# A change to a kernel

A Trainium2 kernel in Tile. Each change is traced through the code before it is run; then its result is given, and at the end why.

## The inputs

From the reference program:

~~~python
D_MODEL = 1024
BATCH = 1
SEQ = 1024
DEPTH = 2
N_MIXERS = 2
N_HEADS = 16
HEAD_DIM = D_MODEL // N_HEADS
CONV_WIDTH = 3
BRANCHES = ((128, 1), (512, 4), (2048, 16))
NUM_BUCKETS = 32
MAX_DISTANCE = 2048
D_FF = ((8 * D_MODEL // 3 + 255) // 256) * 256
EPS = 1e-6
NEG_INF = -1e30
kernel_name = "hybrid_shortconv_dilated_attn_swiglu"
_drawn_inputs = setup_inputs
def setup_inputs(seed: int = 0) -> dict:
    key = jax.random.key(seed)
    ks = jax.random.split(key, 14)
    n_conv = (DEPTH + 1) // 2
    n_attn = DEPTH // 2
    f32 = jnp.float32
    nrm = lambda k, shape, scale: jax.random.normal(k, shape, f32) * scale
    return {
        "x": nrm(ks[0], (BATCH, SEQ, D_MODEL), 1.0),
        "mix_norm": 1.0 + nrm(ks[1], (DEPTH, D_MODEL), 0.05),
        "ffn_norm": 1.0 + nrm(ks[2], (DEPTH, D_MODEL), 0.05),
        "final_norm": 1.0 + nrm(ks[3], (D_MODEL,), 0.05),
        "conv_w_in": nrm(ks[4], (n_conv, D_MODEL, 3 * D_MODEL), D_MODEL ** -0.5),
        "conv_kernel": nrm(ks[5], (n_conv, CONV_WIDTH, D_MODEL), CONV_WIDTH ** -0.5),
        "conv_w_out": nrm(ks[6], (n_conv, D_MODEL, D_MODEL), D_MODEL ** -0.5),
        "attn_w_qkv": nrm(ks[7], (n_attn, D_MODEL, 3 * D_MODEL), D_MODEL ** -0.5),
        "attn_w_out": nrm(ks[8], (n_attn, D_MODEL, D_MODEL), D_MODEL ** -0.5),
        "rel_bias": nrm(ks[9], (NUM_BUCKETS, N_HEADS), 0.2),
        "ffn_w_gate": nrm(ks[10], (DEPTH, D_MODEL, D_FF), D_MODEL ** -0.5),
        "ffn_w_up": nrm(ks[11], (DEPTH, D_MODEL, D_FF), D_MODEL ** -0.5),
        "ffn_w_down": nrm(ks[12], (DEPTH, D_FF, D_MODEL), D_FF ** -0.5),
    }
def setup_inputs(seed=0):
    import zlib
    import numpy as np
    out = dict(_drawn_inputs(seed))
    spreads = {}
    factors = {'rel_bias': 3.245}
    for name, (base, spread) in spreads.items():
        noise = np.random.default_rng([zlib.crc32(name.encode()), seed]).standard_normal(out[name].shape)
        drawn = base * np.exp(spread * noise) if base else spread * noise
        out[name] = __import__('jax').numpy.asarray(drawn.astype(out[name].dtype))
    for name, factor in factors.items():
        out[name] = (out[name] * factor).astype(out[name].dtype)
    return out
~~~

## The kernel

This version passes the check below. Parts that the changes do not touch are left out, as marked.

~~~python
import math
from itertools import chain
from contextlib import ExitStack
import numpy as np
import concourse.bass as bass
import concourse.tile as tile
from concourse import bass_isa, mybir
from concourse._compat import with_exitstack
F32 = mybir.dt.float32
F32R = mybir.dt.float32r
AF = mybir.ActivationFunctionType
ALU = mybir.AluOpType
PSUM = bass.MemoryType.PSUM
DRAM = bass.MemoryType.DRAM
S = 1024
D = 1024
DF = 2816
H = 16
KT = D // 128
FT = DF // 128
HALF = 512
NPAIR = H // 2
# ... lines 23 to 26 left out
WINOGRAD = (1, 2, 6, 5, 7, 3, 4)
DEEP, DEEPER = (2, 4), 10
WARM = 10
def paired(pairs, chunk, tiles):
    order = [f for c in range(0, pairs, chunk) for a in range(2) for f in range(2 * c + a, 2 * (c + chunk), 2)]
# ... lines 32 to 43 stand in the diff
N1, N2 = A1 * E1, A2 * E2
L1 = 15 * A1 + 16
L2 = 3 * A2 + 64
G0 = N1
G3 = G0 + N2
# ... lines 49 to 70 left out
def view(t, off, dims):
    return bass.AP(tensor=t.tensor, offset=t.offset + off, ap=[t.ap[0]] + [list(d) for d in dims])
@with_exitstack
def trunk(ctx: ExitStack, tc: tile.TileContext, x, gains_in, cwi, ck, cwo, wqkv, wo, relb,
# ... lines 75 to 79 left out
    dram = ctx.enter_context(tc.tile_pool(name="dram", bufs=1, space=DRAM))
    ctx.enter_context(tc.manual_schedule())
    def page(name, dt=F32):
        return pages.tile([128, 1024], dt, name=name, tag="page", bufs=PAGES)
    scope = {}
    def half_page(name, dt=F32):
        return scope["pool"].tile([128, 512], dt, name=name, tag="half", bufs=scope["halves"])
    def bank():
        return psum.tile([128, 512], F32, name="bank", tag="bank")
    def half(h):
        return slice(h * HALF, (h + 1) * HALF)
# ... lines 91 to 98 left out
    def split(src, dst=None, eng=nc.vector):
        w = src.shape[1]
        if dst is None:
            if w <= HALF:
                t = page("w", F32R)
                dst = t[:, :w], t[:, HALF:HALF + w]
            else:
                dst = page("w_hi", F32R)[:, :w], page("w_lo", F32R)[:, :w]
        hi, lo = dst
        nc.scalar.activation(hi, src, AF.Copy)
        eng.tensor_tensor(out=lo, in0=src, in1=hi, op=ALU.subtract)
        return hi, lo
    raw_src, raw_tile, raw_state = [], {}, [0]
    ops, made, op_state = [], {}, [0, 0]
# ... lines 113 to 119 left out
    def get_raw(i, ahead=2):
        load_raw(i + ahead)
        return raw_tile[i]
    def ensure(upto):
        while op_state[0] < min(upto + 1, len(ops)):
            key = ops[op_state[0] + 1][0] if op_state[0] + 1 < len(ops) else None
            if key in sums_of:
                sums_of.pop(key)()
            made[op_state[0]] = ops[op_state[0]][1]()
            op_state[0] += 1
    def take(key, ahead=1):
# ... lines 131 to 135 left out
    def add_slab(key, src):
        i = len(raw_src)
        raw_src.append(src)
        ops.append((key, lambda: split(get_raw(i)[:, :src.shape[1]])))
    def add_pair(u, rows, w, eng, upto, low=()):
# ... lines 141 to 158 left out
        def part(m):
# ... lines 160 to 167 left out
    def add_deep(unit, key, u, rows, upto):
# ... lines 169 to 183 left out
        def part(i):
# ... lines 185 to 189 left out
        def early(op):
# ... lines 191 to 201 left out
    def unit_order(nu, conv):
        order = [(0, 1), (1, 1), (0, 2), (1, 2), (2, 1), (2, 2), (3, 1)]
        if conv:
            order += [(3, 2), (4, 1), (4, 2)] + [(u, m) for m in (6, 7, 5, 4) for u in (0, 1)]
            order += [(2, 6), (0, 3), (2, 7), (1, 3), (2, 5), (3, 6), (2, 4), (3, 5), (3, 7), (2, 3), (3, 4), (3, 3)]
        else:
            order += [(3, 2)] + [(u, m) for m in (6, 7, 4, 5) for u in (0, 1)]
            order += [(2, 6), (0, 3), (1, 3), (2, 5), (2, 7)]
            order += [(3, 6), (2, 4), (2, 3), (3, 5), (3, 7), (4, 1), (3, 4), (3, 3)]
            for u in range(4, nu, 2):
                order += [(u, 6), (u, 5), (u, 7), (u + 1, 1), (u, 3), (u + 1, 6), (u + 1, 5), (u + 1, 7)]
                deep = [(u + 1, DEEPER + i) for i in DEEP_ORDER]
                order += deep[:4] + [(u + 1, 3), deep[4]] + [(u + 2, 1)] * (u + 2 < nu) + deep[5:]
            return order
        for u in range(4, nu - 1):
            order += [(u, 6), (u, 5), (u, 7), (u + 1, 1), (u + 1, 2), (u, 4), (u, 3)]
# ... lines 218 to 233 stand in the diff
                ahead.update({m: 6 if u < 5 else 2 * u + 6 for m in (1, 2)})
            elif u < 4:
                a = ((2, 5), (3, 7), (4, 7), (4, 9))[u]
                ahead = {m: a[m > 2] for m in WINOGRAD}
                if u == 2:
                    ahead[6] = 6
                if u < 2:
                    ahead = ({1: 2, 2: 3, 6: 4, 7: 5, 4: 5, 5: 5, 3: 5}, {1: 3, 2: 4, 6: 5, 7: 5, 4: 6, 5: 6, 3: 7})[u]
            elif u % 2:
                ahead = {m: 2 * u + 1 for m in WINOGRAD}
            else:
                ahead = {m: 2 * u + a for m, a in {1: 0 if u > 4 else 3, 6: 1, 5: 2, 7: 3, 3: 3}.items()}
            units.append(add_pair((key, u), [base + r for r in rows], HALF,
# ... lines 247 to 257 stand in the diff
            for n in range(0, KT, 4):
                r = len(raw_src)
                raw_src.extend(w[n + b][:, cols] for b in range(4))
                two = [add_pair((key, c, n + b), (r + b, r + b + 1), chunk * 128,
                                nc.vector,
                                lambda m, r=r: r + (3, 3, 6, 6, 4, 4, 5)[m - 1],
                                (1, 2, 6) if key == CONV and n == 0 else ()) for b in (0, 2)]
                ops.extend(t[m] for m in WINOGRAD for t in two)
        if key == CONV:
            for n in range(KT):
                add_slab(("co", 0, n), w[n][:, :CO * 128])
        for n in range(KT):
            add_slab(last + (n,), w[n][:, CO * 128 if key == CONV else pairs * 256:])
    def add_ffn(i):
        add_units(i, FT, lambda u, n: (wg, wu)[u % 2][i][u - u % 2 + n])
        add_down(i, wd[i], FFN_PAIRS, FFN_CHUNK, ("d", i))
# ... lines 274 to 285 stand in the diff
    add_ffn(1)
    def product(w, ks, acts, banks):
        whi, wlo = w
        n = len(ks)
        for i, k in enumerate(ks):
            ahi, alo = acts[k]
            a = slice(i * 128, (i + 1) * 128)
            first, last = i == 0, i == n - 1
            for (c0, c1), b in banks.items():
                s = slice(c0, c1)
                b = b[:, :c1 - c0]
                nc.tensor.matmul(b, whi[:, a], ahi[:, s], start=first, stop=False)
                nc.tensor.matmul(b, whi[:, a], alo[:, s], start=False, stop=False)
                nc.tensor.matmul(b, wlo[:, a], ahi[:, s], start=False, stop=last)
            yield
    def run(*gens):
        for _ in zip(*gens):
            pass
        for g in gens:
            for _ in g:
                pass
    HALVES = ((0, HALF), (HALF, S))
# ... lines 308 to 313 left out
    X = [None] * KT
    class Norm:
        def __init__(self, gi):
            self.g = gi
            self.h = {}
            self.acc = self.rstd = None
            self.put_off = None
        def flush(self):
            if self.put_off:
                self.put_off()
            self.put_off = None
        def gain(self, k):
            return gains[:, self.g, k:k + 1]
        def square(self, k, c0=0, c1=S, eng=nc.vector):
            s = slice(c0, c1)
            if self.acc is None:
                self.acc = page("acc")
                self.rstd = page("rstd")
            acc = self.acc
            if k == 0:
                nc.scalar.activation(acc[:, s], X[k][:, s], AF.Square)
                self.flush()
                return
            sq = page("sq")
            nc.scalar.activation(sq[:, s], X[k][:, s], AF.Square)
            self.flush()
            self.put_off = lambda: eng.tensor_tensor(out=acc[:, s], in0=acc[:, s], in1=sq[:, s], op=ALU.add)
        def add(self, k):
            hi, lo = page("h_hi", F32R), page("h_lo", F32R)
            nc.scalar.activation(hi, X[k], AF.Identity, scale=self.gain(k))
            nc.vector.scalar_tensor_tensor(lo, X[k], self.gain(k), hi, op0=ALU.mult, op1=ALU.subtract)
            self.h[k] = (hi, lo)
            self.square(k)
        def chained(self, k, c0, c1, late):
# ... lines 348 to 353 left out
            to = half_page("sq") if k > 1 else self.odd if k else acc
            nc.scalar.activation(to, X[k][:, s], AF.Square)
            add = lambda t: nc.vector.tensor_tensor(out=acc, in0=acc, in1=t, op=ALU.add)
# ... lines 357 to 368 left out
            elif k < KT - 1:
                add = lambda t: nc.vector.tensor_tensor(out=self.rest, in0=self.rest, in1=t, op=ALU.add)
# ... lines 371 to 373 left out
        def stats(self, c0, c1):
# ... lines 375 to 401 left out
    def bias_tables():
# ... lines 403 to 411 left out
        for oh, (c0, c1) in zip(ohs, cols):
            w, g = c1 - c0, int(c0 >= G0)
            b = bank()
            nc.tensor.matmul(b[:H, :w], rel, oh[:NBUCKET + 1, :w], start=True, stop=True)
            nc.vector.tensor_copy(t[g][:H, c0 - g * G0:c1 - g * G0], b[:H, :w])
        c0 = N2 - 1 - (3 * A2 + 31 + 63)
        b2, b3 = t[1][:H, c0:c0 + 64], t[1][:H, N2:N2 + 64]
        d, m = half_page("d"), half_page("m")
        d, m = d[:H, :64], m[:H, :64]
        nc.vector.tensor_tensor(out=m, in0=b2, in1=b3, op=ALU.max)
        nc.vector.tensor_tensor(out=d, in0=b2, in1=b3, op=ALU.min)
        nc.vector.tensor_tensor(out=d, in0=d, in1=m, op=ALU.subtract)
        nc.scalar.activation(d, d, AF.Exp)
        nc.scalar.activation(d, d, AF.Ln, bias=1.0)
        nc.vector.tensor_tensor(out=b2, in0=m, in1=d, op=ALU.add)
        nc.gpsimd.dma_start(tables[:, 0:G0], t[0][:H, :G0])
# ... lines 428 to 434 stand in the diff
                          for q in range(pairs) for m in range(1, 8)}
            self.plain = {f: dram.tile([128, S], F32, name=f"plain_{key}_{f}") for f in range(2 * pairs, tiles)}
            self.st, self.quads, self.hid, self.deep = {}, {}, {}, {}
            self.banks = set()
            self.ahead, self.now = 2, 0
            self.slow = ((0, chunk - 1),)
        def page(self, m, k):
            p = page("b", F32R)
            self.b[m][k] = p[:, :HALF], p[:, HALF:]
            return self.b[m][k]
        def hi(self, m, k, t, eng=nc.vector):
            hi, lo = self.page(m, k)
            nc.scalar.activation(hi, t, AF.Copy)
            return lambda: eng.tensor_tensor(out=lo, in0=t, in1=hi, op=ALU.subtract)
        def mm(self, u, m, b, start=False, ahead=None):
            hi, lo = take(("m", (self.key,) + u, m), ahead or self.ahead)
# ... lines 451 to 460 left out
        def add(self, t, b):
            nc.vector.tensor_tensor(out=t, in0=t, in1=b, op=ALU.add)
            return t
        def bank(self):
            b = bank()
            self.banks.add(b.tensor.name)
            return b
        def fresh(self, v, name):
            return half_page(name) if v.tensor.name in self.banks else v
        def first(self, u):
            d = self.st[u]
            if "q" in d:
                self.add(d["u1"], d.pop("q"))
            return d["u1"]
        def products(self, filled, hooks={}):
            for n, (u, m) in enumerate(self.order):
# ... lines 477 to 483 stand in the diff
                if (u, m) in hooks:
                    hooks[u, m]()
                filled(n)
        def whole(self, u, m, d):
            if m == 1:
                d["p"] = self.bank()
            elif m in (2, 5):
# ... lines 491 to 494 left out
            if (u, m) == (0, 6):
                self.first(0)
            if m == 4:
                self.out(u, (1, 0), d.pop("p"))
            elif m == 3:
# ... lines 500 to 506 stand in the diff
        def shallow(self, u, m, d):
            if m == 1:
                d["p"] = self.bank()
            elif m == 5:
# ... lines 511 to 515 left out
            elif m == 3:
                self.out(u, (0, 1), self.add(d.pop("u2"), d.pop("r")))
            if m in (5, 7) and "u3" in d and "r" in d:
                t = half_page("c22")
                nc.vector.tensor_tensor(out=t, in0=d["u3"], in1=d["r"], op=ALU.add)
# ... lines 521 to 542 left out
        def deepen(self, m):
# ... lines 544 to 551 left out
            def parts(t, place):
                if place == "b":
                    to = [quarter(k, 1) for k in range(2)]
                else:
                    if place == "page":
                        w = page("t", F32R)
                        hi, lo = w[:, :HALF], w[:, HALF:]
                    else:
                        hi, lo = half_page("t", F32R), half_page("t", F32R)
                    to = [[x[:, k * 256:k * 256 + 256] for x in (hi, lo)] for k in range(2)]
# ... lines 562 to 615 left out
        def feed(self, c):
            tiles = None
            for m in WINOGRAD + (None,):
# ... lines 619 to 633 left out
                tiles, last = new, m
# ... lines 635 to 642 left out
        def down(self, c, n, feed):
            p, r = {}, {}
            def add(n, h, b):
                if c == 0 and (n, h) not in done:
                    if X[n] is None:
                        X[n] = page("x")
                    nc.scalar.activation(X[n][:, half(h)], b, AF.Copy)
                    done.add((n, h))
                else:
                    nc.vector.tensor_tensor(out=X[n][:, half(h)], in0=X[n][:, half(h)], in1=b, op=ALU.add)
            done = set()
# ... lines 654 to 668 left out
        def idle(self, n):
            pass
        def rest(self, m):
            pass
        def at(self, u, m):
            return self.base + self.order.index((u, m))
        def run(self, start, hooks={}):
            self.base = op_state[1]
            last = self.nu - 1
            def filled(n):
# ... lines 679 to 696 left out
            prep = []
# ... lines 698 to 708 left out
    class Conv(Strassen):
        def __init__(self, norm):
            super().__init__(CONV, norm, 3 * KT // 2, CONV_PAIRS, CONV_CHUNK, KT, x)
            self.c, self.g, self.y, self.waiting = {}, {}, {}, []
            self.ready = False
            self.low = self.halved(range(CO))
        def operand(self, m, k, n, t):
            hi, lo = self.page(m, k)
            nc.scalar.activation(hi, t, AF.Identity, scale=self.norm.gain(n))
            nc.vector.scalar_tensor_tensor(lo, t, self.norm.gain(n), hi, op0=ALU.mult, op1=ALU.subtract)
        def squares(self, *ns):
            norm = self.norm
            if norm.acc is None:
                norm.acc, norm.rstd, self.upper = page("acc"), page("rstd"), page("acc2")
            for n in ns:
                acc = self.upper if n > 3 else norm.acc
                if n % 4 == 0:
                    nc.scalar.activation(acc, X[n], AF.Square)
                else:
                    sq = page("sq")
# ... lines 729 to 742 stand in the diff
            lo = None
            for k in range(4):
                stt(t3[k], X[4 + k][:, b], gain(4 + k), t3[k], op0=ALU.mult, op1=ALU.subtract)
                stt(t2[k], X[k][:, a], gain(k), t3[k], op0=ALU.mult, op1=ALU.add)
                nxt = self.hi(6, k, t2[k])
# ... lines 748 to 754 left out
            los = [self.hi(7, k, t3[k]) for k in range(4)]
# ... lines 756 to 782 left out
        def conv(self, t, j, h):
# ... lines 784 to 796 left out
        def work(self, u, c, v):
            q, part = divmod(u, 3)
# ... lines 799 to 817 left out
        def step(self, upto):
            while self.waiting and (upto is None or upto > 0):
                cost = next(self.waiting[0], None)
                if cost is None:
                    self.waiting.pop(0)
                elif upto is not None:
                    if cost == 0:
                        return
                    upto -= cost
        def idle(self, n):
            if self.ready:
                self.step(2)
# ... lines 830 to 861 left out
        def out(self, u, c, v):
            self.waiting.append(self.work(u, c, v))
        def mix(self, group1):
            norm = self.norm
            prep = self.operands()
            stats = norm.stats(0, S)
            def start(n):
# ... lines 869 to 906 left out
                elif n == 18:
                    nc.vector.tensor_tensor(out=norm.acc, in0=norm.acc, in1=self.upper, op=ALU.add)
                    del self.upper
                elif n == 20:
                    self.ahead = 3
            def gather():
                next(stats)
            def spread():
                run(stats)
                nc.scalar.activation(norm.acc, norm.rstd, AF.Square)
                self.ready = True
            self.base = op_state[1]
            ensure(self.at(0, 1))
            next(prep)
# ... lines 921 to 926 stand in the diff
            self.f, self.xg, self.xd, self.gate, self.storing, self.silus = {}, {}, {}, {}, [], {}
        def scaled(self, n, h, t, x=None):
            rstd = self.norm.rstd[:, half(h)]
            if x is None:
                nc.vector.scalar_tensor_tensor(t, X[n][:, half(h)], self.norm.gain(n), rstd, op0=ALU.mult, op1=ALU.mult)
            else:
                nc.vector.tensor_tensor(out=t, in0=x, in1=rstd, op=ALU.mult)
            return t
        def first_half(self):
            lo = None
            for k in range(KT):
                t = self.scaled(k, 0, half_page("hcol"))
                self.f[k] = t
                nxt = self.hi(1 + k // 4, k % 4, t)
# ... lines 941 to 953 left out
        def second_half(self):
            tt = lambda out, a, b, op: nc.vector.tensor_tensor(out=out, in0=a, in1=b, op=op)
            rstd = self.norm.rstd[:, half(1)]
# ... lines 957 to 1011 left out
        def idle(self, n):
            for key in [k for k, (m, f) in self.silus.items() if m < n]:
                self.silus.pop(key)[1]()
            last = n + 1 == len(self.order)
            for _ in range(100 if last else 1):
                while self.storing and (last or self.storing[0][0] < n) and next(self.storing[0][1], self) is self:
                    self.storing.pop(0)
        def feed_forward(self, stats, last_step, after, final=None):
            prep = []
# ... lines 1021 to 1050 left out
    def by_columns(key, ks, acts, pieces, each, between, wide=4, ahead=1, added=lambda i, n: None):
# ... lines 1052 to 1068 left out
    spill = [dram.tile([128, 1024], F32, name=f"spill{n}") for n in range(KT)]
    def into_ffn(i, norm):
# ... lines 1071 to 1073 left out
        def step(k):
            next(pre[0], None)
            sw.gained(k)
# ... lines 1077 to 1109 left out
        def last_step():
            run(pre[0])
            norm.flush()
        return sw, group1, norm.stats(HALF, S), last_step
    def load_bias(h):
        t = scope["pool"].tile([128, L1 + L2], F32, name="bias", tag="bias", bufs=2)
        base = tables.offset + h * G3
        nc.sync.dma_start(t[:, 0:L1], bass.AP(tensor=tables.tensor, offset=base, ap=[[1, 8], [A1, 16], [1, L1]]))
        nc.sync.dma_start(t[:, L1:L1 + L2], bass.AP(tensor=tables.tensor, offset=base + G0,
                                                    ap=[[1, 32], [A2, 4], [1, L2]]))
        return t
    odram = [dram.tile([128, 1024], F32, name=f"odram{n}") for n in range(NPAIR)]
    vdram = [dram.tile([S, 256], F32, name=f"vdram{g}") for g in range(NPAIR // 2)]
# ... lines 1123 to 1168 stand in the diff
            v = page("v")
            for b4 in range(4):
# ... lines 1171 to 1178 stand in the diff
                    if k % 2:
                        yield
                nc.scalar.activation(v[:, b4 * 256:b4 * 256 + 256], b, AF.Identity, scale=norm.r[:, t:t + 1])
                yield
            vd = vdram[g]
            for r in range(4):
                nc.sync.dma_start(bass.AP(vd.tensor, vd.offset + (512 * j + r) * 256,
                                          [[16 * 256, 32], [4 * 256, 4], [1, 256]]), v[32 * r:32 * r + 32])
        def load_values(p):
            src = vdram[p // 2]
            for a in range(2):
                off = src.offset + p % 2 * 128 + a * 64
                dims = slice(128 * a, 128 * a + 64)
                nc.scalar.dma_start(vx[:, 0:8, dims], bass.AP(src.tensor, off, [[256, 128], [128 * 256, 8], [1, 64]]))
# ... lines 1193 to 1225 stand in the diff
            st.update(lf=lf, lh=lh, ld=ld, lp=lp)
            klass = lambda u: kc[:, u * 128:u * 128 + 128]
            block = lambda u: ks[:, u * 128:u * 128 + 128]
            def mm(o, k, qoff, qdims):
                nc.tensor.matmul(o, k, view(qs, qoff, qdims), start=True, stop=False)
                nc.tensor.matmul(o, k, view(q2, qoff, qdims), start=False, stop=True)
            kd = [[128, 4], [1, 32]]
            for c in range(2):
# ... lines 1234 to 1237 left out
                for ih in range(2):
                    nc.vector.tensor_tensor(out=view(lf, ih * HALF + 64 * c, [[128, 4], [32, 2], [1, 32]]),
# ... lines 1240 to 1253 left out
            for j in range(0, 8, 2):
# ... lines 1255 to 1266 left out
                step = blk(j + 2) - blk(j + 1) if n == 2 else 8
# ... lines 1268 to 1289 left out
        def values(p, a, st):
# ... lines 1291 to 1313 left out
            n0 = slice(64 * a, 64 * a + 64)
# ... lines 1315 to 1320 left out
        def finish(p):
# ... lines 1322 to 1346 left out
            def parts(h):
# ... lines 1348 to 1368 left out
        def attended():
            while put_off:
                p, o, z = put_off.pop()
                nc.vector.tensor_tensor(out=o, in0=o, in1=z, op=ALU.mult)
                nc.gpsimd.dma_start(odram[p], o)
        put_off = []
        OZ, acts = {}, {}
        def slot(n, dense, ndense, late=0, hook=iter(())):
            def other(k):
                for _ in range(k):
                    next(dense, None)
            p, a = divmod(n, 2)
            if n < H:
                new = dict(bias=bias.pop(n))
                sc = scores(p, a, new)
            else:
# ... lines 1385 to 1390 stand in the diff
                    OZ[q] = page("o"), page("z")
                old = live.pop(n - 1)
                old.update(o=OZ[q][0], z=OZ[q][1])
# ... lines 1394 to 1400 stand in the diff
                used += 1
            for i in range(8):
                next(sc, None)
                next(pv, None)
                next(pv, None)
                if i >= late and i % 2 == 0:
                    other(1)
# ... lines 1408 to 1415 stand in the diff
                load_values(p)
            left = max(ndense - used, 0)
# ... lines 1418 to 1428 stand in the diff
                if i >= SOFT:
                    next(hook, None)
                other(left * (i + 1) // 8 - left * i // 8)
            run(extra)
        def load_attended(ps):
            raw = {p: page("oin") for p in ps}
            for p in ps:
                nc.sync.dma_start(raw[p], odram[p])
            return raw
        def split_attended(raw):
            return {p: split(t) for p, t in raw.items()}
        def out_product(g, ps, acts):
            for n in range(KT):
                w = take(("ao", g, n))
                for k in range(n, min(n + 3, KT)):
                    if X[k] is None:
                        X[k] = page("x")
                        nc.sync.dma_start(X[k], spill[k])
                for c in HALVES:
# ... lines 1448 to 1483 stand in the diff
        run(dense)
        return acts
    nc.scalar.dma_start(gains, gains_in)
    def load_first():
# ... lines 1488 to 1492 left out
        half_of = lambda t, src, h: nc.sync.dma_start(t[:, half(h)], src[:, half(h)])
# ... lines 1494 to 1516 left out
    for _ in range(WARM):
        nc.tensor.matmul(warm[:, :128], ones, ones, start=True, stop=True)
    last_part = []
    with tc.tile_pool(name="first", bufs=1) as scope["pool"]:
        scope["halves"] = 20
        conv = Conv(Norm(0))
# ... lines 1523 to 1537 stand in the diff
        group1("ao", range(AO, 8), acts)
        norm = Norm(4)
        def final(key, ks, hid):
            pieces = ((0, HALF), (HALF, 768), (768, S))
            sums, scale = [], []
            def each(n, c):
                s = slice(*c)
                if norm.acc is None:
                    norm.acc, norm.rstd = page("acc"), page("rstd")
# ... lines 1547 to 1581 left out
            def spread(diag):
                b = bank()
                w = diag.shape[1]
                nc.tensor.matmul(b[:, :w], ones, diag, start=True, stop=True)
                return b[:, :w]
# ... lines 1587 to 1602 left out
            last = len(pieces) - 1
# ... lines 1604 to 1606 left out
            rstd = spread(diag)
# ... lines 1608 to 1610 left out
def layouts(i):
# ... lines 1612 to 1614 left out
    def rows(w, pairs, chunk):
        k = w.shape[0] // 128
        return tiles(w).reshape(-1, 128, k, 128)[:, :, paired(pairs, chunk, k)].reshape(-1, 128, w.shape[0])
# ... lines 1618 to 1651 left out
~~~

## The check

Each version is built for the chip and then run in the instruction-level simulator with its race detector on. The run must end, and the outputs must be finite and agree with the reference within bounds. A version can fail by a data race, a semaphore race, a deadlock, NaN or inf, wrong values, a read of memory that it has not written, or a refusal by the build. The simulator fills memory that was never written with NaN and refuses most reads of bytes that still belong to an earlier tile. Tile gives a tile its slot at its first write; tiles of one tag take their slots in the order in which the code first writes them, while other ready work may be reordered; a deadlock over slots is found when the kernel is built.

## Change 1, to the kernel above

~~~diff
--- before.py
+++ after.py
@@ -32,12 +32,14 @@
     return order + list(range(2 * pairs, tiles))
 FFN_PAIRS, FFN_CHUNK = 9, 3
 CONV_PAIRS, CONV_CHUNK, CO = 0, 1, 4
-CONV = "conv"
+CONV, QK = "conv", "qk"
+QK_PAIRS = 6
 PAGES = 41
 SOFT = 4
 FIN0 = 2
 AO_WIDE = 5
 AO = 5
+FILL = (("v", 0), ("v", 1), ("v", 2), ("qk", 6), ("v", 3), ("qk", 7))
 DEEP_ORDER = (1, 2, 5, 6, 7, 3, 4)
 A1, E1 = 23, 31
 A2, E2 = 95, 7
@@ -218,16 +220,17 @@
         u = nu - 1
         return order[:-1] + [(u, 6), (u, 5), (u, 7), (u - 1, 3), (u, 4), (u, 3)]
     def add_units(key, nu, column):
+        early = key in (CONV, QK)
         units, slabs, base = [], {}, len(raw_src)
         raw_base[key] = base
         for u in range(nu):
-            if key == CONV:
+            if early:
                 rows = ((0, 1), (2, 6), (3, 7, 8), (4, 9, 10), (5, 11, 12))[u] if u < 5 else (2 * u + 3, 2 * u + 4)
             else:
                 rows = ((0, 1), (2, 5), (3, 6), (4, 7))[u] if u < 4 else (2 * u, 2 * u + 1)
             for n in range(len(rows)):
                 slabs[rows[n]] = column(u, n % 2)
-            if key == CONV:
+            if early:
                 a = {0: (6, 6, 6, 7, 7), 1: (6, 6, 7, 8, 8), 2: (8, 9, 9, 10, 10), 3: (10, 11, 12, 12, 13),
                      4: (12, 14, 13, 14, 15)}.get(u, (2 * u + 6,) * 5)
                 ahead = dict(zip((6, 7, 5, 4, 3), a))
@@ -247,11 +250,11 @@
                                   nc.vector,
                                   lambda m, a=ahead: base + a[m],
                                   {0: (5, 4), 1: (2, 5, 4), 2: (1, 2)}.get(u, ()) if key == CONV else ()))
-            if key != CONV and u > 4 and u % 2:
+            if not early and u > 4 and u % 2:
                 add_deep(units[u], key, u, [[base + r - 2 * (1 - v) for r in rows] for v in range(2)],
                          lambda i, u=u: base + 2 * u + {1: 1, 2: 1, 3: 3, 4: 3}.get(i, 2))
         raw_src.extend(slabs[r] for r in range(len(slabs)))
-        ops.extend(units[u][m] for u, m in unit_order(nu, key == CONV))
+        ops.extend(units[u][m] for u, m in unit_order(nu, early))
     def add_down(key, w, pairs, chunk, last):
         for c in range(0, pairs, chunk):
             cols = slice(c * 256, (c + chunk) * 256)
@@ -274,12 +277,14 @@
     add_units(CONV, 3 * KT // 2, lambda u, n: cwi[(1, 2, 0)[u % 3] * KT + u // 3 * 2 + n])
     add_down(CONV, cwo, CONV_PAIRS, CONV_CHUNK, ("co", 1))
     add_ffn(0)
-    for p in range(NPAIR):
-        for part in (1, 0):
-            add_slab(("qkv", p, part), wqkv[part * KT + p])
-        if p == 0 or p % 2 and p < NPAIR - 1:
+    add_units(QK, QK_PAIRS, lambda u, n: wqkv[(KT, 0)[n] + u])
+    for kind, g in FILL:
+        if kind == "v":
             for j in range(2):
-                add_slab(("v", (p + 1) // 2, j), wqkv[2 * KT + (p + 1) // 2 * 2 + j])
+                add_slab(("v", g, j), wqkv[2 * KT + 2 * g + j])
+        else:
+            for part in (1, 0):
+                add_slab(("qkv", g, part), wqkv[part * KT + g])
     for g in range(2):
         for n in range(KT):
             add_slab(("ao", g, n), wo[n][:, g * AO * 128:(AO * 128, D)[g]])
@@ -428,7 +433,9 @@
         nc.gpsimd.dma_start(tables[:, G0:G3], t[1][:H, :N2])
     class Strassen:
         def __init__(self, key, norm, nu, pairs, chunk, tiles, source):
-            self.key, self.norm, self.nu, self.order = key, norm, nu, unit_order(nu, key == CONV)
+            self.key, self.norm, self.nu = key, norm, nu
+            self.early = key in (CONV, QK)
+            self.order = unit_order(nu, self.early)
             self.pairs, self.chunk, self.tiles, self.source = pairs, chunk, tiles, source
             self.b = {m: [None] * 4 for m in range(1, 8)}
             self.parts = {(q, m): dram.tile([128, HALF], F32, name=f"part_{key}_{q}_{m}")
@@ -477,7 +484,7 @@
                 d = self.st.setdefault(u, {})
                 if m > DEEPER:
                     self.deeper(u, m - DEEPER)
-                elif self.key != CONV and u > 3:
+                elif not self.early and u > 3:
                     self.shallow(u, m, d)
                 else:
                     self.whole(u, m, d)
@@ -500,7 +507,7 @@
                 self.out(u, (0, 1), self.add(d.pop("u2"), d.pop("r")))
             elif m in (5, 7) and "u3" in d and "r" in d:
                 self.out(u, (1, 1), self.add(d.pop("u3"), d["r"]))
-            if m == 2 and u > 4 or (u, m) == (0, 4) or self.key == CONV and (u, m) == (3, 7):
+            if m == 2 and u > 4 or (u, m) == (0, 4) or self.early and (u, m) == (3, 7):
                 for x in {0: range(4), 3: (4,)}.get(u, (u,)):
                     self.out(x, (0, 0), self.first(x))
                     del self.st[x]["u1"]
@@ -729,14 +736,17 @@
                     nc.scalar.activation(sq, X[n], AF.Square)
                     nc.gpsimd.dma_start(out=acc, in_=sq, accum_op=ALU.add)
         def operands(self):
+            a = half(0)
+            for k in range(4):
+                self.operand(1, k, k, X[k][:, a])
+            yield
+            for k in range(4):
+                self.operand(2, k, 4 + k, X[4 + k][:, a])
+            yield
+            yield from self.differences()
+        def differences(self):
             gain, stt = self.norm.gain, nc.vector.scalar_tensor_tensor
             a, b = half(0), half(1)
-            for k in range(4):
-                self.operand(1, k, k, X[k][:, a])
-            yield
-            for k in range(4):
-                self.operand(2, k, 4 + k, X[4 + k][:, a])
-            yield
             t3, t2 = [half_page("t3") for k in range(4)], [half_page("t2") for k in range(4)]
             for k in range(4):
                 nc.scalar.activation(t3[k], X[k][:, b], AF.Identity, scale=gain(k))
@@ -921,6 +931,95 @@
             ensure(self.at(0, 2))
             self.run(start, {(0, 3): gather, (2, 5): spread})
             group1("co", self.plain, self.hid)
+    by_time = lambda t: view(t, 0, [[1, 16], [16, 32]])
+    by_residue = lambda t: view(t, 0, [[32, 16], [1, 32]])
+    class QueryKey(Conv):
+        def __init__(self, norm):
+            Strassen.__init__(self, QK, norm, QK_PAIRS, 0, 1, 0, None)
+            self.waiting, self.ready = [], False
+            self.kq = {(p, part): dram.tile([256, S], F32, name=f"kq{p}_{part}")
+                       for p in range(NPAIR) for part in range(2)}
+        def tail(self, n):
+            self.operand(1 + n // 4, n % 4, n, X[n][:, half(0)])
+            self.norm.square(n)
+            nc.scalar.dma_start(spill[n], X[n])
+        def emit(self, p, part, h, v):
+            t, rstd = half_page("kq"), self.norm.rstd[:, half(h)]
+            if part == 1:
+                nc.vector.tensor_tensor(out=by_time(t), in0=by_residue(v), in1=by_residue(rstd), op=ALU.mult)
+            else:
+                nc.vector.scalar_tensor_tensor(t, v, 0.125, rstd, op0=ALU.mult, op1=ALU.mult)
+            yield 1
+            to = self.kq[p, part]
+            hi, lo = half_page("kq_hi", F32R), half_page("kq_lo", F32R)
+            split(t, (hi, lo))
+            nc.gpsimd.dma_start(to[:128, half(h)], hi.bitcast(F32))
+            nc.gpsimd.dma_start(to[128:, half(h)], lo.bitcast(F32))
+            yield 1
+        def work(self, u, c, v):
+            yield from self.emit(u, 1 - c[0], c[1], v)
+        def mix(self):
+            norm = self.norm
+            prep = self.differences()
+            stats = norm.stats(0, S)
+            x12 = []
+            def start(n):
+                if n == 0:
+                    next(prep)
+                    ensure(self.at(2, 2))
+                elif n == 1:
+                    next(prep)
+                elif n == 3:
+                    self.first(0)
+                    ensure(self.at(4, 1))
+                elif n == 4:
+                    self.first(1)
+                    ensure(self.at(4, 2))
+                elif n == 5:
+                    ensure(self.at(0, 6))
+                elif n == 6:
+                    ensure(self.at(1, 6))
+                elif n == 7:
+                    next(prep)
+                elif n == 8:
+                    self.first(2)
+                    ensure(self.at(0, 7))
+                elif n == 9:
+                    next(prep)
+                    next(prep)
+                elif n in (10, 12):
+                    next(prep)
+                elif n == 11:
+                    next(prep)
+                    self.first(3)
+                elif n == 13:
+                    self.first(4)
+                elif n == 14:
+                    next(prep, None)
+                elif n == 20:
+                    self.ahead = 3
+            def gather():
+                next(stats)
+            def spread():
+                run(stats)
+                self.ready = True
+            def load():
+                for k in range(4):
+                    x12.append(half_page("x12"))
+                    nc.sync.dma_start(x12[k], spill[k][:, half(1)])
+            def last_operand():
+                self.b[8] = [None] * 4
+                for k in range(4):
+                    self.operand(8, k, k, x12[k])
+            def filled(n):
+                start(n)
+                self.idle(n)
+            norm.flush()
+            self.base = op_state[1]
+            ensure(self.at(0, 2))
+            self.products(filled, {(1, 2): gather, (3, 1): spread, (5, 1): load, (5, 7): last_operand})
+            self.h = [[self.b[1 + 7 * h * (k < 4) + (1 + h) * (k > 3)][k % 4] for k in range(KT)] for h in range(2)]
+            self.step(None)
     class Swiglu(Strassen):
         def __init__(self, i, norm):
             super().__init__(i, norm, FT, FFN_PAIRS, FFN_CHUNK, FT, spill)
@@ -1123,46 +1222,27 @@
     zdram = [[dram.tile([2, S], F32, name=f"{x}dram{n}") for x in "zr"] for n in range(NPAIR)]
     def blk(j):
         return (j // 4) * HALF + (j % 4) * 8
-    def attention(norm):
+    def attention(norm, qk):
         KS, KC, QS, wv = {}, {}, {}, []
         qlo = [scope["pool"].tile([128, S], F32R, name=f"ql{a}") for a in range(2)]
         for a in range(2):
             nc.gpsimd.memset(qlo[a][64 - 64 * a:128 - 64 * a].bitcast(F32), 0.0)
         vx = scope["pool"].tile([128, 16, 192], F32, name="vx", tag="vx", bufs=1)
         nc.vector.memset(vx[:, :, 64:128], 1.0)
-        by_time = lambda t: view(t, 0, [[1, 16], [16, 32]])
-        by_residue = lambda t: view(t, 0, [[32, 16], [1, 32]])
-        parts = {}
-        def qkv(p, first=False):
-            parts[p] = {}
-            held = []
-            def evacuate(part, h, b):
-                rstd = norm.rstd[:, half(h)]
-                t = parts[p][part, h] = half_page("kq")
-                if part == 1:
-                    nc.vector.tensor_tensor(out=by_time(t), in0=by_residue(b), in1=by_residue(rstd), op=ALU.mult)
-                else:
-                    nc.vector.scalar_tensor_tensor(t, b, 0.125, rstd, op0=ALU.mult, op1=ALU.mult)
-            stats = None
+        def projections(p):
+            late = []
             for part in (1, 0):
                 w = take(("qkv", p, part), 2 - part)
                 for h in range(2):
                     b = bank()
-                    yield from product(w, range(KT), norm.h, {HALVES[h]: b})
-                    held.append((part, h, b))
-                    if first and (part, h) in ((0, 0), (0, 1)):
-                        stats = stats or norm.stats(0, S)
-                        next(stats, None)
-                    if not first or (part, h) == (0, 1):
-                        for e in held:
-                            evacuate(*e)
-                        held.clear()
+                    for _ in product(w, range(KT), qk.h[h], {HALVES[0]: b}):
+                        if late and next(late[0], None) is None:
+                            late.pop()
+                        yield
+                    late.append(qk.emit(p, part, h, b))
+                    next(late[0])
                     yield
-            if first:
-                yield from value_tiles(0, 0)
-            n = p - 1
-            if first or n < NPAIR - 2:
-                yield from value_tiles(0 if first else n // 2 + 1, 1 if first else n % 2)
+            run(*late)
         def value_tiles(g, j):
             if j == 0:
                 wv[:] = [take(("v", g, i), 1) for i in range(2)]
@@ -1171,8 +1251,8 @@
                 t = 4 * j + b4
                 b = bank()[:, :256]
                 for k in range(KT):
-                    (hi, lo), (whi, wlo) = norm.h[k], wv[k // 4]
-                    a, c = slice(t * 128, t * 128 + 128), slice(k % 4 * 256, k % 4 * 256 + 256)
+                    (hi, lo), (whi, wlo) = qk.h[j][k], wv[k // 4]
+                    a, c = slice(b4 * 128, b4 * 128 + 128), slice(k % 4 * 256, k % 4 * 256 + 256)
                     nc.tensor.matmul(b, hi[:, a], whi[:, c], start=k == 0, stop=False)
                     nc.tensor.matmul(b, hi[:, a], wlo[:, c], start=False, stop=False)
                     nc.tensor.matmul(b, lo[:, a], whi[:, c], start=False, stop=k == KT - 1)
@@ -1193,33 +1273,25 @@
                 for h in range(2):
                     nc.scalar.dma_start(vx[:, 8 + 4 * h:12 + 4 * h, dims],
                                         bass.AP(src.tensor, off + 512 * 256 * h, [[1024, 128], [256, 4], [1, 64]]))
-        def split_kq(p):
-            t = parts[p]
-            KS[p] = page("ka", F32R), page("kb", F32R)
-            KC[p] = page("kca", F32R), page("kcb", F32R)
-            QS[p] = page("qa", F32R), page("qb", F32R)
-            (ka, kb), (qa, qb) = KS[p], QS[p]
-            sub = lambda out, a, b: nc.vector.tensor_tensor(out=out, in0=a, in1=b, op=ALU.subtract)
-            copy = lambda out, a: nc.scalar.activation(out, a, AF.Copy)
+        def load_kq(n):
+            p, a = divmod(n, 2)
+            k, q = qk.kq[p, 1], qk.kq[p, 0]
+            rows = lambda t, r: bass.AP(t.tensor, t.offset + r * S, [[S, 64], [1, S]])
+            n0, n1 = (slice(64 * i, 64 * i + 64) for i in (a, 1 - a))
+            KS[n], QS[n] = page("ka", F32R), page("qa", F32R)
+            nc.sync.dma_start(KS[n][n0].bitcast(F32), rows(k, 64 * a))
+            nc.sync.dma_start(KS[n][n1].bitcast(F32), rows(k, 128 + 64 * a))
+            for m in (n0, n1):
+                nc.sync.dma_start(QS[n][m].bitcast(F32), rows(q, 64 * a))
+            nc.sync.dma_start(qlo[a][n0].bitcast(F32), rows(q, 128 + 64 * a))
+        def classes(n):
+            KC[n] = page("kca", F32R)
             for h in range(2):
-                s, k, q = half(h), t[1, h], t[0, h]
-                copy(ka[0:64, s], k[0:64])
-                copy(kb[64:128, s], k[64:128])
-                copy(qa[0:64, s], q[0:64])
-                copy(qb[64:128, s], q[64:128])
-                yield
-                sub(ka[64:128, s], k[0:64], ka[0:64, s])
-                sub(kb[0:64, s], k[64:128], kb[64:128, s])
-                copy(qa[64:128, s], q[0:64])
-                copy(qb[0:64, s], q[64:128])
-                yield
-                for kt, kc in zip(KS[p], KC[p]):
-                    copy(kc[:, s], view(kt, h * HALF, [[1, 4], [4, 128]]))
-                sub(qlo[0][0:64, s], q[0:64], qa[0:64, s])
-                sub(qlo[1][64:128, s], q[64:128], qb[64:128, s])
+                nc.scalar.activation(KC[n][:, half(h)], view(KS[n], h * HALF, [[1, 4], [4, 128]]), AF.Copy)
                 yield
         def scores(p, a, st):
-            ks, kc, qs = KS[p][a], KC[p][a], QS[p][a]
+            n = 2 * p + a
+            ks, kc, qs = KS[n], KC[n], QS[n]
             q2 = qlo[a]
             bias = st["bias"]
             lf, lh, ld, lp = page("lf"), half_page("lh"), page("ld"), page("lp")
@@ -1385,6 +1457,7 @@
                 sc = iter(())
             if n + 1 < H:
                 bias[n + 1] = load_bias(n + 1)
+                load_kq(n + 1)
             if n:
                 q, b = divmod(n - 1, 2)
                 if b == 0:
@@ -1394,7 +1467,7 @@
                 pv = values(q, b, old)
             else:
                 pv = iter(())
-            extra = iter(())
+            extra = later = iter(())
             used = 0
             if a == 0 and n and not late:
                 other(1)
@@ -1408,8 +1481,8 @@
                     used += 1
             run(sc)
             run(pv)
-            if a == 1 and p + 1 < NPAIR:
-                extra = split_kq(p + 1)
+            if n + 1 < H:
+                later = classes(n + 1)
             if a == 0 and p:
                 extra = finish(p - 1)
             if a == 0 and n < H:
@@ -1418,11 +1491,11 @@
             for i in range(8):
                 if a == 1 and i == 2:
                     attended()
-                if a == 1 or i < FIN0 or i > SOFT:
+                if i < FIN0 or i > SOFT:
                     next(extra, None)
+                if i > SOFT:
+                    next(later, None)
                 if i == SOFT:
-                    if a == 1:
-                        run(extra)
                     if n < H:
                         live[n] = new
                         run(softmax(new))
@@ -1448,36 +1521,34 @@
                     b = bank()
                     yield from product(w, ps, acts, {c: b})
                     add_to_x(n, {c: b})
-        for n in range(KT):
-            nc.scalar.dma_start(spill[n], X[n])
-            X[n] = None
+        X[:] = [None] * KT
         bias = {0: load_bias(0)}
-        later = iter(())
-        for i, _ in enumerate(qkv(0, first=True)):
-            if i == 4 * (KT + 1) - 1:
-                later = split_kq(0)
-            next(later, None)
-        run(later)
+        load_kq(0)
+        for j in range(2):
+            run(value_tiles(0, j))
+        run(classes(0))
         live = {}
         ahead_ao = [k for k, f in ops].index(("ao", 1, AO_WIDE - 1))
-        for p in range(NPAIR):
-            last = p == NPAIR - 1
-            if p < NPAIR - 2:
-                dense = qkv(p + 1)
-            elif not last:
-                done = load_attended(range(AO))
-                first = {}
-                def halves():
-                    for q, t in done.items():
-                        first[q] = split(t)
-                        yield
-                dense = chain(qkv(p + 1), out_product(0, range(AO), first))
-            hook = halves() if p == NPAIR - 2 else iter(())
-            slot(2 * p, dense, 24 if last else 29 if p == NPAIR - 2 else 27, 3 if last else 0, hook)
+        done, first = {}, {}
+        def fill():
+            for kind, g in FILL[1:]:
+                if kind == "qk":
+                    yield from projections(g)
+                else:
+                    for j in range(2):
+                        yield from value_tiles(g, j)
+            yield from out_product(0, range(AO), first)
+        def halves():
+            for q, t in done.items():
+                first[q] = split(t)
+                yield
+        dense = fill()
+        for n in range(H):
+            if n == H - 4:
+                done.update(load_attended(range(AO)))
+            hook = halves() if n == H - 4 else iter(())
+            slot(n, dense, 20 if n > H - 4 else 15, 3 if n == H - 2 else 0, hook)
             run(hook)
-            slot(2 * p + 1, dense, 22 if last else 27)
-            if p < NPAIR - 2:
-                run(dense)
         acts.update(split_attended(load_attended(range(AO, 7))))
         ensure(ahead_ao)
         slot(H, dense, 20)
@@ -1523,15 +1594,17 @@
         sw, group1, *rest = into_ffn(0, Norm(2))
         conv.mix(group1)
         norm = Norm(1)
+        qk = QueryKey(norm)
         tab = bias_tables()
         def after(n):
-            norm.add(n)
+            qk.tail(n)
             if n in (0, 2):
                 next(tab, None)
         sw.feed_forward(*rest, after)
+        qk.mix()
     with tc.tile_pool(name="second", bufs=1) as scope["pool"]:
         scope["halves"] = 8
-        acts = attention(norm)
+        acts = attention(norm, qk)
     with tc.tile_pool(name="third", bufs=1) as scope["pool"]:
         scope["halves"] = 20
         sw, group1, *rest = into_ffn(1, Norm(3))
~~~

### Trace

1. Inventory, in diff order.
- Constants: `QK`, `QK_PAIRS = 6`, `FILL`.
- `add_units`, `unit_order` and `Strassen`: `early` covers conv and qk.
- Weight stream: a qk unit block, then `v`/`qkv` slabs in `FILL` order.
- `operands` is split, giving `differences`.
- `QueryKey`: 16 DRAM tiles `kq`, half tiles `kq`, `kq_hi`, `kq_lo`, `x12`, and pages `b[1..8]`.
- `attention`: `projections`, `value_tiles` on `qk.h`, `load_kq`, `classes`; `slot` loses `split_kq`; one `fill` generator spans all slots.
- Call site: `tail(n)`, then `qk.mix()` in the "first" pool.

2. Do the unit rows stay contiguous for six units? u=0..4 give (0,1), (2,6), (3,7,8), (4,9,10), (5,11,12); u=5 gives (13,14). That is 0..14, fifteen slabs without a hole. `column(u, n % 2)` reads `wqkv[8+u]` for K and `wqkv[u]` for Q; a third row repeats K. The raw lookahead at u=5 reaches base+16, which is into the two `v` slabs that follow, so it exists.

3. Is the order complete? `unit_order(6, True)`: 7+3+8+12 = 30 entries. Then u=4 adds (4,6), (4,5), (4,7), (5,1), (5,2), (4,4), (4,3); the last is dropped, and (5,6), (5,5), (5,7), (4,3), (5,4), (5,3) follow. That is 42 = 6*7, each once. `ops` and `self.order` call the same function with the same flag, so takes match makes.

4. Does an output land in the right place? `emit(u, 1 - c[0], c[1], v)`: row 0 is column n=0, that is K, part 1; row 1 is Q, part 0. `whole` emits (1,0) on m=4 and (0,1) on m=3, so the second index is the time half. The K path multiplies by rstd with the residue view and the Q path by 0.125, as the removed `evacuate` did. Each has at most one PSUM input, since rstd is an SBUF page.

5. Which operands does `qk.h` name? For h=0, `b[1]` and `b[2]`, written by `tail` from `X[n][:, half(0)]`. For h=1 and k<4 the index is 8, written by `last_operand`; for k>3 it is 3. Product 3 feeds only output (0,1) after u2, which makes it the lower right block, X[4+k] second half. The lines writing `b[3]` are left out (756 to 782); the algebra is consistent with that block.

6. `x12` reads `spill[k][:, half(1)]`. `tail` stores `spill[n]` from X[n] in the place where `norm.add(n)` read the final value, so the bytes are written and tracked. `load` runs at (5,1), index 33, and `last_operand` at (5,7), after that product. By then operands 5, 6 and 7 have had their last product, freeing 12 pages for the four new ones. At index 33 the queue of outputs has drained at two yields per product since `spread`, so four half slots out of 20 are plausible.

7. PSUM banks at the moved hooks. `gather` at (1,2): p0, q0, p1, q1 are live. `first(0)` and `first(1)` at n=3, 4 release two. At (3,1): p0..p3 and q2, five, plus the statistics' own banks. At (4,2): p0..p4, q3, q4 make seven. No overrun of eight appears if the gathered bank is evacuated early; the body of `stats` is left out.

8. Pages in `mix`: X takes 8, b[1..7] take 28, and acc and rstd take 2, so 38 if all of them were live together. The conv phase has acc2 and sq besides. X is last read by `differences` and the spill, so it goes early. The number of yields in `differences` is in left-out lines, so the plain `next(prep)` calls cannot be counted.

9. Splitting through DRAM. `kq` rows 0..127 hold hi and 128..255 lo. For n=1, a=1: KS rows 64..127 take hi rows 64..127, and rows 0..63 take 128+64, lo of the same head. This matches the old `kb`. QS takes hi twice. qlo[1] rows 64..127 take lo, while the memset zeroed 0..63. Each AP steps partitions in dim 0 only. The sync read after gpsimd write needs a full semaphore wait, because the Trainium skill (DMA) says queue order does not order them; both go through Tile-tracked tensors, so the wait is generated.

10. Is `kq[6]` written before `load_kq(12)`, issued at slot 11? Yields: `value_tiles` 4*(4+1) = 20 per j, 40 per g; `projections` 4*9 = 36. After v1 40, v2 80, qk6 116, v3 156, qk7 192. Slots 0..10 consume 11*15 = 165, past 116. `load_kq(14)` is issued at slot 13 after 13*15 = 195. The trailing `run(*late)` executes on step 193, so it is inside by three steps.

11. Values: `load_values(p)` in slot 2p. g=1 at slot 4 has over 60 against 41; g=2 at slot 8 has over 120 against 81; g=3 at slot 12 has over 180 against 157. All stores precede the loads.

12. Step 193 also enters `out_product` in slot 12. Are `first[k]` present? With 5 used, left=10 gives cumulative 1,2,3,5,6,7,8,10: step 193 falls at i=6, and 194 and 195 at i=7. The hook runs at i=4..7 before `other`, so `first` holds 0..2 at i=6 and 0..3 at i=7. Needed are k=0, then 1 and 2. Closed. `odram[4]` is stored by `attended()` in slot 11, before `load_attended` at slot 12.

13. `late` in `projections`: the first `next` multiplies, the one after k=0 splits and stores, the one after k=1 returns None and pops. So `late[0]` is always the newest when `next(late[0])` runs. `classes` has two yields and gets i=5,6,7, so KC is whole before the next slot. qlo[a] is rewritten one slot after its reader's scores were issued, and that order is tracked.

14. Do objects outlive the "first" pool? `b`, acc and rstd are pages of the outer pool. `norm.r` is made in `stats`, now run in "first" and read in "second". Its allocation is left out, so it stays a residual doubt. `scores` now sets `n` and later tests `n == 2`; the lines between are left out, and a generator that tested it before must bind it itself.

15. Weighing: no fault is established. The riskiest new access is the read of `kq[7]` at slot 13, closed by `slot(n, dense, 20 if n > H - 4 else 15, ...)` giving 195 steps against 193. What remains is `norm.r`'s pool, the yields of `differences`, and slot pressure in `mix`. The forecast is a pass.

Verdict before the run: it passes the check (chance of passing: 76 in 100).

### Result

The version passed the check. It also gave the right result on a Trainium2 chip.

## Why change 1 passed

A near version was refused by the build:

~~~text
ValueError: only gpsimd can initiate dmas that cast (dtypes that differ, or float32r to float32r), but attempted to cast in_=AP(tensor=Tile(name='kq0_1_2937', shape=VecI64([256, 1024]), dtype=dt.float32r, base_partition=0, manual_sbuf_range=None, manual_base_name=None, donated_from=None), offset=0, ap=[[1024, 64], [1, 1024]], const_val=None, runtime_checks=(), dep_tracking_offset=None) to out=AP(tensor=Tile(name='ka_10050', shape=VecI64([128, 1024]), dtype=dt.float32r, base_partition=0, manual_sbuf_range=None, manual_base_name=None, donated_from=None), offset=0, ap=[[1024, 64], [1, 1024]], const_val=None, runtime_checks=(), dep_tracking_offset=None)
[cut]
~~~

From that version to this one:

~~~diff
--- before.py
+++ after.py
@@ -938,5 +938,5 @@
             Strassen.__init__(self, QK, norm, QK_PAIRS, 0, 1, 0, None)
             self.waiting, self.ready = [], False
-            self.kq = {(p, part): dram.tile([256, S], F32R, name=f"kq{p}_{part}")
+            self.kq = {(p, part): dram.tile([256, S], F32, name=f"kq{p}_{part}")
                        for p in range(NPAIR) for part in range(2)}
         def tail(self, n):
@@ -954,6 +954,6 @@
             hi, lo = half_page("kq_hi", F32R), half_page("kq_lo", F32R)
             split(t, (hi, lo))
-            nc.gpsimd.dma_start(to[:128, half(h)], hi)
-            nc.gpsimd.dma_start(to[128:, half(h)], lo)
+            nc.gpsimd.dma_start(to[:128, half(h)], hi.bitcast(F32))
+            nc.gpsimd.dma_start(to[128:, half(h)], lo.bitcast(F32))
             yield 1
         def work(self, u, c, v):
@@ -1280,9 +1280,9 @@
             n0, n1 = (slice(64 * i, 64 * i + 64) for i in (a, 1 - a))
             KS[n], QS[n] = page("ka", F32R), page("qa", F32R)
-            nc.sync.dma_start(KS[n][n0], rows(k, 64 * a))
-            nc.sync.dma_start(KS[n][n1], rows(k, 128 + 64 * a))
+            nc.sync.dma_start(KS[n][n0].bitcast(F32), rows(k, 64 * a))
+            nc.sync.dma_start(KS[n][n1].bitcast(F32), rows(k, 128 + 64 * a))
             for m in (n0, n1):
-                nc.sync.dma_start(QS[n][m], rows(q, 64 * a))
-            nc.sync.dma_start(qlo[a][n0], rows(q, 128 + 64 * a))
+                nc.sync.dma_start(QS[n][m].bitcast(F32), rows(q, 64 * a))
+            nc.sync.dma_start(qlo[a][n0].bitcast(F32), rows(q, 128 + 64 * a))
         def classes(n):
             KC[n] = page("kca", F32R)
~~~

The place that could break most easily is the new trip of the projected keys and queries through DRAM. `emit` makes float32r tiles `kq_hi` and `kq_lo`, and `load_kq` brings them back to the float32r pages `ka` and `qa` and to `qlo` by `nc.sync.dma_start`.

The rule comes from the message and agrees with the Trainium skill's DMA page. Only gpsimd may start a DMA that casts, and a float32r source is read as float32, so a float32r destination always casts.

The near version declared `self.kq` as `F32R` and called `nc.sync.dma_start(KS[n][n0], rows(k, 64 * a))`. The message names that kind of pair: source `kq0_1`, destination `ka`, both float32r. Its gpsimd stores had float32r on both sides too, but that queue may cast.

Here `kq` is `F32`, and every load writes a view such as `KS[n][n0].bitcast(F32)`. Both ends are therefore float32 and nothing casts. The stores `hi.bitcast(F32)` and `lo.bitcast(F32)` likewise move bytes unchanged, so the values rounded by `split` should come back as they left.

Timing holds as well. `kq[7]` is complete on step 193 of `fill`, and `load_kq(14)` follows 195 steps. The chip run gave the right result.

The trace in hindsight. The deciding risk was missed: step 9 checked rows, halves and order of the same DMAs but never their dtypes or the `bitcast(F32)` views. Its rows are right.

Step 10 is false in "inside by three steps": 195 less 193 is two. The other counts hold: 42 products, 36 and 20 yields, 192 in all.

Step 8's "so 38" covers only X, `b`, `acc` and `rstd`. `split` also draws `page("w")`, so the sum is incomplete against `PAGES = 41`.

Steps 5, 7, 8 and 14 rested partly on left-out lines. The pass settles, for the check, the `b[3]` block, the yields of `differences`, slot pressure in `mix`, and `norm.r` and `n == 2`.

To carry over. When a change sends float32r tiles through DRAM, check the dtype of both ends of each DMA against its issuing engine: on sync or scalar a float32r destination counts as a cast, so both ends need a float32 view.
